# A change to a kernel

A Trainium2 kernel in Tile. Each change is traced through the code before it is run; then its result is given, and at the end why.

## The inputs

From the reference program:

~~~python
D_MODEL = 1024
BATCH = 1
SEQ = 512
DEPTH = 1
N_HEADS = 16
HEAD_DIM = 64
N_KV = 4
HPG = N_HEADS // N_KV
ATTN_DIM = N_HEADS * HEAD_DIM
KV_DIM = N_KV * HEAD_DIM
CMP_BLOCK = 32
CMP_STRIDE = 16
CMP_HIDDEN = 256
SEL_BLOCK = 64
N_SEL = 16
WINDOW = 512
Q_BLOCK = 128
FORCE_BONUS = 1e4
LRU_WIDTH = 1024
LRU_BLOCKS = 16
LRU_BW = LRU_WIDTH // LRU_BLOCKS
CONV_W = 4
LRU_C = 8.0
D_FF = -(-8 * D_MODEL // 768) * 256
IN_DIM = ATTN_DIM + 6 * KV_DIM + 3 * N_HEADS + 2 * LRU_WIDTH + 2 * D_MODEL
EPS = 1e-6
DEPTH_2 = 2
CHUNK = 64
QBLK = 128
POOL_WIDTH = D_MODEL
POOL_GROUPS = 4
POOL_GROUP = POOL_WIDTH // POOL_GROUPS
POOL_WINDOWS = (2, 4, 8, 16)
DIFF_QK_DIM = 128
DIFF_V_DIM = 2 * DIFF_QK_DIM
DIFF_HEADS = D_MODEL // DIFF_V_DIM
DIFF_QK_WIDTH = DIFF_HEADS * 2 * DIFF_QK_DIM
DIFF_V_WIDTH = DIFF_HEADS * DIFF_V_DIM
ROT_DIM = DIFF_QK_DIM // 4
ROPE_THETA = 500000.0
N_BRANCHES = 2
IN_WIDTH = POOL_WIDTH + 2 * DIFF_QK_WIDTH + DIFF_V_WIDTH + N_BRANCHES * D_MODEL
def setup_inputs(seed=0):
    out = dict(first_inputs(seed))
    for name, value in second_inputs(seed + 1).items():
        if name != "x":
            out[name + "_2"] = value
    return out
def setup_inputs(seed=0):
    import zlib
    import numpy as np
    out = dict(_drawn_inputs(seed))
    spreads = {}
    factors = {'norm1_g': 4.325,
     'q_norm_g': 8.0,
     'k_norm_g': 8.0,
     'cmp_pos_k': 8.0,
     'cmp_b1_k': 8.0,
     'cmp_b2_k': 21.795,
     'cmp_b1_v': 23.353,
     'cmp_b2_v': 8.0,
     'lru_ba': 8.0,
     'lru_bi': 8.0,
     'norm2_g': 3.099,
     'norm1_g_2': 2.991,
     'q_norm_g_2': 7.037,
     'k_norm_g_2': 6.734,
     'lam_k1_2': 3.096,
     'subln_g_2': 35.154,
     'pool_scale_2': 5.596,
     'norm2_g_2': 3.45}
    for name, (base, spread) in spreads.items():
        noise = np.random.default_rng([zlib.crc32(name.encode()), seed]).standard_normal(out[name].shape)
        drawn = base * np.exp(spread * noise) if base else spread * noise
        out[name] = __import__('jax').numpy.asarray(drawn.astype(out[name].dtype))
    for name, factor in factors.items():
        out[name] = (out[name] * factor).astype(out[name].dtype)
    return out
~~~

## The kernel

This version passes the check below. Parts that the changes do not touch are left out, as marked.

~~~python
import math
from contextlib import ExitStack
import numpy as np
import concourse.bass as bass
import concourse.tile as tile
from concourse import mybir
from concourse.masks import make_identity
from concourse._compat import with_exitstack
F32 = mybir.dt.float32
F32R = mybir.dt.float32r
I32 = mybir.dt.int32
AF = mybir.ActivationFunctionType
OP = mybir.AluOpType
PSUM = bass.MemoryType.PSUM
DRAM = bass.MemoryType.DRAM
P = 128
T = 512
NT = T // P
D = 1024
KC = D // P
FF = 2816
FC = FF // P
EPS = 1e-6
BIG = 1e30
GELU_C = math.sqrt(2.0 / math.pi)
SLOPES = [float(s) for s in np.power(2.0, -8.0 * np.arange(1, 17) / 16).astype(np.float32)]
COLS = {}
ROWS = {}
def _layout(table, items):
    o = 0
    for name, n in items:
        table[name] = (o, n)
        o += n
    return o
NCOL = _layout(COLS, [
    ("g1", 8), ("g2", 8), ("cw", 32), ("cb", 8), ("ba", 8), ("bi", 8), ("lam", 8),
    ("posk", 16), ("posv", 16),
    ("g1_0", 8), ("g1_1", 8), ("g2_0", 8), ("g2_1", 8), ("sub_0", 2), ("sub_1", 2), ("ps_0", 8), ("ps_1", 8),
])
NROW = _layout(ROWS, [
    ("qg", 64), ("kg", 192), ("b2k", 64), ("b2v", 64),
    ("qg_0", 128), ("qg_1", 128), ("kg_0", 128), ("kg_1", 128),
])
POOL_W = (2, 4, 8, 16)
class Piece:
    def __init__(self, ap, n=1024, name=""):
        self.ap = ap
        self.name = name
        self.n = n
        self.f = self.H = self.L = None
class Prog:
    def __init__(self):
        self.steps = []
    def add(self, fn, pieces=()):
        self.steps.append((list(pieces), fn))
class HL:
    __slots__ = ("H", "L")
    def __init__(self, H, L):
        self.H = H
        self.L = L
@with_exitstack
def two_blocks(ctx: ExitStack, tc: tile.TileContext, I, out, dbg=None, upto=None, on_step=None):
    nc = tc.nc
    PE, ACT, DVE, POOL, SP = nc.tensor, nc.scalar, nc.vector, nc.gpsimd, nc.sync
    const = ctx.enter_context(tc.tile_pool(name="const", bufs=1))
    slots = ctx.enter_context(tc.tile_pool(name="slots", bufs=1))
    wpool = ctx.enter_context(tc.tile_pool(name="wpool", bufs=1))
    tmp = ctx.enter_context(tc.tile_pool(name="tmp", bufs=1))
    psum = ctx.enter_context(tc.tile_pool(name="psum", bufs=1, space=PSUM))
    dram = ctx.enter_context(tc.tile_pool(name="dram", bufs=1, space=DRAM))
    NS = 70
    uid = [0]
    def nm(s):
        uid[0] += 1
        return f"{s}{uid[0]}"
    def slot(dt=F32, n=512):
        return slots.tile([P, n], dt, tag="s" if n == 512 else "s2", name=nm("s"), bufs=NS if n == 512 else 1)
    def tp(shape, dt=F32, tag="tmp", bufs=2):
        return tmp.tile(shape, dt, tag=tag, name=nm(tag), bufs=bufs)
    def bank(tag, bufs, shape=(P, 512), dt=F32):
        return psum.tile(list(shape), dt, tag=tag, name=nm(tag), bufs=bufs)
    def gbank(shape=(P, 512)):
        return bank("g", 3, shape)
    def sbank(shape=(P, 512)):
        return bank("s", 2, shape)
    def tbank(shape=(P, 512)):
        return bank("t", 2, shape)
    def obank(shape=(P, 512)):
        return bank("o", 1, shape)
    def f32(ap):
        return ap.bitcast(F32)
    def mm(o, l, r, start, stop):
        PE.matmul(o, l, r, start=start, stop=stop, skip_group_check=True)
    def tt(o, a, b, op, eng=None):
        (eng or DVE).tensor_tensor(o, a, b, op)
    def stt(o, a, s, b, op0, op1):
        DVE.scalar_tensor_tensor(o, a, s, b, op0=op0, op1=op1)
    def ts(o, a, s1, op0, s2=None, op1=None):
        if op1 is None:
            DVE.tensor_scalar(o, a, s1, None, op0=op0)
        else:
            DVE.tensor_scalar(o, a, s1, s2, op0=op0, op1=op1)
    def act(o, a, f, **kw):
        ACT.activation(o, a, f, **kw)
    def rsqrt(o, v, n):
        t = tp([P, n], tag="rq", bufs=2)
        DVE.tensor_scalar(t.bitcast(I32), v.bitcast(I32), 1, None, op0=OP.logical_shift_right)
        DVE.tensor_scalar(o.bitcast(I32), t.bitcast(I32), -1.0, float(0x5F3759DF), op0=OP.mult, op1=OP.add)
        for _ in range(3):
            tt(t, o, o, OP.mult)
            stt(t, t, -0.5, v, OP.mult, OP.mult)
            stt(o, t, 1.5, o, OP.add, OP.mult)
    def split(o, src, eng=None):
        act(o.H, src, AF.Copy)
        tt(o.L, src, f32(o.H), OP.subtract, eng)
    def dump(name, ap):
        if dbg is not None and name in dbg:
            SP.dma_start(dbg[name], ap)
    cols = const.tile([P, NCOL], F32, name="cols")
    SP.dma_start(cols, I["cols"])
    rows = const.tile([P, NROW], F32, name="rows")
    def col(name, i=0):
        o, _ = COLS[name]
        return cols[:, o + i:o + i + 1]
    def row(name, a=0, n=None):
        o, m = ROWS[name]
        return rows[:, o + a:o + a + (n or m)]
    ident = const.tile([P, P], F32, name="ident")
    make_identity(nc, ident)
    ones = const.tile([P, P], F32, name="ones")
    POOL.memset(ones, 1.0)
    def load(name, shape):
        t = const.tile(list(shape), F32, name=name)
        SP.dma_start(t, I[name])
        return t
    WF, WH = 3, 3
    stream = []
    state = {"dma": 0, "split": 0, "cur": 0}
    def w_dma(upto_i):
        while state["dma"] < min(upto_i, len(stream)):
            p = stream[state["dma"]]
            p.f = wpool.tile([P, 1024], F32, tag="wf", name=nm("wf"), bufs=WF)
            SP.dma_start(p.f[:, :p.n], p.ap)
            state["dma"] += 1
    def w_split(upto_i, pool_l=False):
        while state["split"] < min(upto_i, len(stream)):
            i = state["split"]
            w_dma(i + 1)
            p = stream[i]
            h = wpool.tile([P, 1024], F32R, tag="wh", name=nm("wh"), bufs=WH)
            act(h[:, :p.n], p.f[:, :p.n], AF.Copy)
            l = wpool.tile([P, 1024], F32R, tag="wl", name=nm("wl"), bufs=WH)
            tt(l[:, :p.n], p.f[:, :p.n], f32(h)[:, :p.n], OP.subtract, POOL if pool_l else DVE)
            p.H, p.L = h, l
            state["split"] += 1
    prog = Prog()
    mode = {"pool_l": False}
    def emit():
        stream.clear()
        for pieces, _ in prog.steps:
            stream.extend(pieces)
        for n, (pieces, fn) in enumerate(prog.steps):
            if on_step:
                on_step(n, pieces[0].name if pieces else fn.__qualname__.split(".")[-1] if "lambda" not in fn.__qualname__ else
                        "L" + str(fn.__code__.co_firstlineno))
            if pieces:
                w_split(state["cur"] + len(pieces), mode["pool_l"])
                state["cur"] += len(pieces)
            fn()
            if pieces:
                for p in pieces:
                    p.f = p.H = p.L = None
                w_dma(state["cur"] + WF - 1)
                w_split(state["cur"] + 2, mode["pool_l"])
    def fm_blocks(ps, piece, blocks, first, last):
        n = len(blocks)
        for i, (b, x) in enumerate(blocks):
            c = slice(b * P, (b + 1) * P)
            mm(ps, piece.H[:, c], x.H, first and i == 0, False)
            mm(ps, piece.H[:, c], x.L, False, False)
            mm(ps, piece.L[:, c], x.H, False, last and i == n - 1)
    def fm_unit(piece, xs, evac):
        def fn():
            ps = gbank()
            fm_blocks(ps, piece, list(enumerate(xs)), True, True)
            evac(ps)
        prog.add(fn, [piece])
    def fm_pair(pa, pb, xs, ea, eb, between=None):
        def fn():
            x = list(enumerate(xs))
            a, b = gbank(), gbank()
            fm_blocks(a, pa, x[:-1], True, False)
            fm_blocks(b, pb, x[:-1], True, False)
            fm_blocks(a, pa, x[-1:], False, True)
            fm_blocks(b, pb, x[-1:], False, True)
            if between:
                between()
            ea(a)
            eb(b)
        prog.add(fn, [pa, pb])
    def tm_unit(p0, p1, xs, part, last=None):
        W = {}
        def half(h):
            def fn():
                if h == 0:
                    W[0], W[1] = (p0.H, p0.L), (p1.H, p1.L)
                ps = gbank((P, 2, 256))
                for k in range(KC):
                    wH, wL = W[k // 4]
                    x = xs[k]
                    w = slice((k % 4) * 256, (k % 4 + 1) * 256)
                    for e in range(2):
                        t = 2 * h + e
                        c = slice(t * P, (t + 1) * P)
                        mm(ps[:, e, :], x.H[:, c], wH[:, w], k == 0 and e == 0, False)
                        mm(ps[:, e, :], x.H[:, c], wL[:, w], False, False)
                        mm(ps[:, e, :], x.L[:, c], wH[:, w], False, k == KC - 1 and e == 1)
                part(h, ps)
                if h == 1:
                    W.clear()
                    if last:
                        last()
            return fn
        return [lambda: prog.add(half(0), [p0, p1]), lambda: prog.add(half(1))]
    class Norm:
        pass
    def norm_begin():
        n = Norm()
        n.acc = None
        n.count = 0
        return n
    def scaled(x, gain):
        o = HL(slot(F32R), slot(F32R))
        act(o.H, x, AF.Copy, scale=gain)
        stt(o.L, x, gain, f32(o.H), OP.mult, OP.subtract)
        return o
    def norm_tile(n, k, x, gain):
        o = scaled(x, gain)
        if n.acc is None:
            n.acc = slot()
            tt(n.acc, x, x, OP.mult, POOL)
# ... lines 242 to 250 left out
    def tok_rstd(accs, width):
        ps = tbank()
        for t in range(NT):
            for i, a in enumerate(accs):
                mm(ps[:, t:t + 1], a[:, t * P:(t + 1) * P], ones[:, 0:1], i == 0, i == len(accs) - 1)
        v = tp([P, NT], tag="rv", bufs=2)
        ts(v, ps[:, :NT], 1.0 / width, OP.mult, EPS, OP.add)
        r = tp([P, NT], tag="rt", bufs=2)
        rsqrt(r, v, NT)
        return r
    def tok_bcast(r):
        ps = tbank()
        d = slot()
        for t in range(NT):
            c = slice(t * P, (t + 1) * P)
            ts(d[:, c], ident, r[:, t:t + 1], OP.mult)
            mm(ps[:, c], ones, d[:, c], True, True)
        o = slot()
        act(o, ps, AF.Copy)
        return o
    def norm_end(n):
        n.r = tok_rstd(n.acc if isinstance(n.acc, list) else [n.acc], D)
        n.bc = tok_bcast(n.r)
    def transpose(o, i):
        PE.transpose(o, i, ident)
    xs = [None] * KC
    X = [None] * KC
# ... lines 278 to 299 left out
    S = {}
    def consts_1():
        SP.dma_start(rows, I["rows"].to_broadcast([P, NROW]))
        S["kgq"] = const.tile([P, 3, 64], F32, name="kgq")
# ... lines 304 to 324 left out
        t = [const.tile([P, 8], F32, name=f"sp{i}") for i in range(7)]
# ... lines 326 to 339 left out
        S["A"] = const.tile([P, 8], F32, name="spA")
        ts(S["A"], t[6], -4.0, OP.mult)
        S["hA"] = const.tile([P, 8], F32, name="sphA")
        ts(S["hA"], t[6], -2.0, OP.mult)
        S["hba"] = const.tile([P, 16], F32, name="hba")
        ts(S["hba"], cols[:, COLS["ba"][0]:COLS["ba"][0] + 16], 0.5, OP.mult)
    def wsrc(name, i):
        return Piece(I[name][i], name=f"{name}{i}")
    KV = {"k": [None] * 4, "v": [None] * 4}
    def cmp_unit(c, j):
        def evac(ps):
            for g, lo in ((2 * j, 0), (2 * j + 1, 64)):
                a = slot()
                tt(a[lo:lo + 64, :], ps[lo:lo + 64, :], n1.bc[lo:lo + 64, :], OP.mult)
                if lo == 0:
                    act(a[64:128, 0:511], a[0:64, 1:512], AF.Copy)
                else:
                    act(a[0:64, 1:512], a[64:128, 0:511], AF.Copy)
                KV[c][g] = a
        return wsrc("wcmp", (0 if c == "k" else 2) + j), evac
    Z = {}
    def cmp_z(c):
        pos = cols[:, COLS["pos" + c][0]:COLS["pos" + c][0] + 16]
        zf = [slot() for _ in range(4)]
        for q in range(4):
            POOL.memset(zf[q].rearrange("p (l g n) -> p l g n", l=4, g=4)[:, :, :, 31:32], 0.0)
            for g in range(4):
# ... lines 367 to 371 left out
                tt(z, s, pos[:, 4 * q:4 * q + 4, None].to_broadcast([P, 4, 31]), OP.add, POOL)
        zz = []
        for q in range(4):
            o = HL(slot(F32R), slot(F32R))
            split(o, zf[q])
            zz.append(o)
        Z[c] = zz
        KV[c] = None
    def cmp_hidden(c):
        st = {}
        for q in range(4):
            pc = wsrc("w1" + c, q)
            def fn(q=q, pc=pc):
# ... lines 385 to 394 left out
                if q == 3:
                    x1 = tp([P, 256], tag="c1")
                    tt(x1, ps, S["b1"][:, 256 * "kv".index(c):256 * "kv".index(c) + 256], OP.add)
                    S["hid" + c] = gelu2(x1, 256, "cg")
                    Z[c] = None
            prog.add(fn, [pc])
    def gelu2(x, n, tag):
        u = tp([P, n], tag=tag + "u")
        act(u, x, AF.Square)
        stt(u, u, 1.0 / 0.044715, x, OP.add, OP.mult)
        act(u, u, AF.Tanh, scale=GELU_C * 0.044715)
        stt(u, u, 1.0, x, OP.add, OP.mult)
        return u
    def cmp_out_k():
        hid = S["hidk"]
        pt = tbank((P, 2, 2 * P))
        for c in range(2):
            transpose(pt[:, c, :P], hid[:, c * P:(c + 1) * P])
        ht = tp([P, 2, P], tag="ht")
        act(ht, pt[:, :, :P], AF.Copy, scale=0.5)
        ps = tbank()
        for c in range(2):
            mm(ps[:, :64], ht[:, c, :], S["w2k"][:, c, :], c == 0, c == 1)
        kc = tp([P, 64], tag="kc")
        tt(kc, ps[:, :64], row("b2k"), OP.add)
        sq = tp([P, 64], tag="kcs")
        tt(sq, kc, kc, OP.mult)
        v = tp([P, 1], tag="kcv")
        DVE.tensor_reduce(v, sq, axis=mybir.AxisListType.X, op=OP.add)
        ts(v, v, 1.0 / 64, OP.mult, EPS, OP.add)
        r = tp([P, 1], tag="kcr")
        rsqrt(r, v, 1)
        kd = tp([P, 2, 64], tag="kd")
        for d in range(2):
            stt(kd[:, d, :], kc, r, S["kgq"][:, 0, :], OP.mult, OP.mult)
        pt = tbank()
        transpose(pt[:, :P], kd.rearrange("p a b -> p (a b)"))
        S["kcT"] = HL(const.tile([P, P], F32R, name="kcH"), const.tile([P, P], F32R, name="kcL"))
        split(S["kcT"], pt[:, :P])
    def cmp_out_v():
# ... lines 435 to 449 left out
        S["vc"] = const.tile([P, 4, P], F32R, name="vc")
        act(S["vc"][:, :, 0:64], vf, AF.Copy)
        tt(S["vc"][:, :, 64:128], vf, f32(S["vc"])[:, :, 0:64], OP.subtract)
    def nsa_gates():
# ... lines 454 to 457 left out
        for t in range(NT):
            for k in range(KC):
                mm(ps[:, t, :48], X[k][:, t * P:(t + 1) * P], wg[:, k, :], k == 0, k == KC - 1)
        hr = tp([P, NT], tag="hr", bufs=1)
        ts(hr, n1.r, 0.5, OP.mult)
        S["gate"] = const.tile([P, NT, 48], F32, name="gate")
        for t in range(NT):
            act(S["gate"][:, t, :], ps[:, t, :48], AF.Tanh, scale=hr[:, t:t + 1])
        ts(S["gate"], S["gate"], 0.5, OP.mult, 0.5, OP.add)
        for k in range(KC):
            X[k] = None
    LR = [dict() for _ in range(KC)]
    lru = [None] * KC
    m1d = [dram.tile([P, 512], F32, name=f"m1d{k}") for k in range(KC)]
    t3d = [dram.tile([P, 512], F32, name=f"t3d{k}") for k in range(KC)]
    def lru_x(k):
        def evac(ps):
            xb = slot()
            tt(xb, ps, n1.bc, OP.mult)
            xc = slot()
            cw = COLS["cw"][0] + 4 * k
            ts(xc, xb, cols[:, cw + 3:cw + 4], OP.mult, col("cb", k), OP.add)
            for j in range(3):
                d = 3 - j
                stt(xc[:, d:], xb[:, :T - d], cols[:, cw + j:cw + j + 1], xc[:, d:], OP.mult, OP.add)
            LR[k]["xc"] = xc
        return wsrc("wlx", k), evac
    def lru_g(k):
        def evac(ps):
            x = slot()
            tt(x, ps, n1.bc, OP.mult)
            g = slot()
            act(g, x, AF.Square)
            stt(g, g, 1.0 / 0.044715, x, OP.add, OP.mult)
            act(g, g, AF.Tanh, scale=GELU_C * 0.044715)
            stt(g, g, 1.0, x, OP.add, OP.mult)
            LR[k]["g"] = g
        return wsrc("wlg", k), evac
    def lru_ri(k):
        L = LR[k]
        xc = L["xc"]
        pr, pi = sbank(), sbank()
        mm(pr, S["bd"][0, k // 4][:, k % 4, :], xc, True, True)
        mm(pi, S["bd"][1, k // 4][:, k % 4, :], xc, True, True)
        t1 = slot()
        act(t1, pr, AF.Tanh, scale=0.5, bias=S["hba"][:, k:k + 1])
        t2 = slot()
        act(t2, pi, AF.Tanh, scale=0.5, bias=S["hba"][:, 8 + k:9 + k])
        stt(xc, t2, 1.0, xc, OP.add, OP.mult)
        v0 = slot()
        act(v0, t1, AF.Exp, scale=S["A"][:, k:k + 1], bias=S["A"][:, k:k + 1])
        th = slot()
        act(th, t1, AF.Tanh, scale=S["hA"][:, k:k + 1], bias=S["hA"][:, k:k + 1])
        ts(v0, v0, 0.5, OP.mult, 0.5, OP.add)
        p = slot()
        stt(p, th, 1.0, v0, OP.subtract, OP.mult)
        stt(v0, p, 2.0, v0, OP.add, OP.mult)
        a = slot()
        stt(a, th, 1.0, v0, OP.add, OP.mult)
        tt(xc, xc, v0, OP.mult, POOL)
        L["th"], L["a"] = th, a
    def lru_sqrt(ks):
        for k in ks:
            act(LR[k]["th"], LR[k]["th"], AF.Sqrt, scale=-1.0)
    def lru_scan(k):
        L = LR[k]
        tt(L["xc"], L["xc"], L["th"], OP.mult, POOL)
        h = slot()
        DVE.tensor_tensor_scan(h, L["a"], L["xc"], 0.0, op0=OP.mult, op1=OP.add)
        stt(h, h, 0.5, L["g"], OP.mult, OP.mult)
        if k == 0:
            dump("lru0", h)
        lru[k] = HL(slot(F32R), slot(F32R))
        split(lru[k], h)
        LR[k] = None
    mg1 = [None] * KC
    def gate_t(store, name, k):
        def evac(ps):
            z = slot()
            tt(z, ps, n1.bc, OP.mult)
            store[k] = slot()
            act(store[k], z, AF.Tanh, scale=0.5)
        return wsrc(name, k), evac
    def mg1_unit(k):
        piece, ev = gate_t(mg1, "wmg1", k)
        def evac(ps):
            ev(ps)
            SP.dma_start(t3d[k], mg1[k])
        return piece, evac
    def o_lru(k):
        def evac(ps):
            m = slot()
            SP.dma_start(m, t3d[k])
            stt(m, m, 1.0, ps, OP.add, OP.mult)
            SP.dma_start(m1d[k], m)
        return wsrc("wol", k), evac
    QT, KT, VT = {}, {}, {}
    def heads_norm(zs, n, width, hs=None):
        sq = tp([P, NT * n, width], tag="hsq", bufs=1)
        act(sq, zs, AF.Square)
        ss = tp([P, NT * n], tag="hss")
        DVE.tensor_reduce(ss, sq, axis=mybir.AxisListType.X, op=OP.add)
        ts(ss, ss, 1.0 / width, OP.mult, EPS, OP.add)
        r = tp([P, NT * n], tag="hr_")
        rsqrt(r, ss, NT * n)
        return r
    def tok_evac(nrm, shape):
        zz = []
        def part(h, ps):
            if h == 0:
                zz.append(tp([P, NT, *shape], tag="zs", bufs=1))
            for e in range(2):
                t = 2 * h + e
                act(zz[0][:, t].rearrange("p a b -> p (a b)"), ps[:, e, :], AF.Copy, scale=nrm.r[:, t:t + 1])
        return part, zz
    def q_unit(g):
        part, zz = tok_evac(n1, (4, 64))
        def evac():
            zs = zz.pop()
            z3 = zs.rearrange("p t h d -> p (t h) d")
            r = heads_norm(z3, 4, 64)
            rr = r.rearrange("p (t h) -> p t h", t=NT)
            tt(rr, rr, S["hs"][:, None, 4 * g:4 * g + 4].to_broadcast([P, NT, 4]), OP.mult)
            tt(z3, z3, r[:, :, None].to_broadcast([P, 16, 64]), OP.mult)
            S["zq", g] = zs
        def tail():
            zs = S.pop(("zq", g))
            for hp in range(2):
                pt = tbank()
                for t in range(NT):
                    transpose(pt[:, t * P:(t + 1) * P], zs[:, t, 2 * hp:2 * hp + 2, :].rearrange("p a b -> p (a b)"))
                for e in range(2):
                    q = slot(F32R)
                    lo = 64 * e
                    act(q[0:64, :], pt[lo:lo + 64, :], AF.Copy)
                    tt(q[64:128, :], pt[lo:lo + 64, :], f32(q)[0:64, :], OP.subtract)
                    QT[4 * g + 2 * hp + e] = q
        return [wsrc("wq", 2 * g), wsrc("wq", 2 * g + 1)], part, evac, tail
    def kv_unit(g):
        part, zz = tok_evac(n1, (4, 64))
        def evac():
            zs = zz.pop()
            sq = tp([P, NT, 2, 64], tag="hsq", bufs=1)
            act(sq, zs[:, :, 0:2, :], AF.Square)
            ss = tp([P, NT * 2], tag="hss")
            DVE.tensor_reduce(ss, sq.rearrange("p t c d -> p (t c) d"), axis=mybir.AxisListType.X, op=OP.add)
            ts(ss, ss, 1.0 / 64, OP.mult, EPS, OP.add)
            r = tp([P, NT, 2], tag="hr_")
            rsqrt(r.rearrange("p t c -> p (t c)"), ss, NT * 2)
            kd = tp([P, NT, 2, 2, 64], tag="hsq", bufs=1)
            for c in range(2):
                tt(zs[:, :, c, :], zs[:, :, c, :], r[:, :, c:c + 1].to_broadcast([P, NT, 64]), OP.mult)
                for d in range(2):
                    tt(kd[:, :, c, d, :], zs[:, :, c, :],
                       S["kgq"][:, c + 1:c + 2, :].to_broadcast([P, NT, 64]), OP.mult)
            S["kd", g] = kd
            vs = []
            for c in range(2):
                v = slot(F32R)
                vv = v.rearrange("p (t e d) -> p t e d", t=NT, e=2)
                act(vv[:, :, 0, :], zs[:, :, 2 + c, :], AF.Copy)
                tt(vv[:, :, 1, :], zs[:, :, 2 + c, :], f32(vv)[:, :, 0, :], OP.subtract)
                vs.append(v)
            VT[g] = vs
        def tail():
            kd = S.pop(("kd", g))
            ks = []
            for c in range(2):
                pt = tbank()
                for t in range(NT):
                    transpose(pt[:, t * P:(t + 1) * P], kd[:, t, c].rearrange("p a b -> p (a b)"))
                o = HL(slot(F32R), slot(F32R))
                split(o, pt)
                ks.append(o)
            KT[g] = ks
        return [wsrc("wkv", 2 * g), wsrc("wkv", 2 * g + 1)], part, evac, tail
    PC = {}
    def cmp_scores(g):
        ps = sbank((P, NT, 4, 32))
        for i in range(NT):
            for hl in range(4):
                q = QT[4 * g + hl][:, i * P:(i + 1) * P]
                mm(ps[:, i, hl, :], q, S["kcT"].H[:, 32 * g:32 * g + 32], True, False)
                mm(ps[:, i, hl, :], q, S["kcT"].L[:, 32 * g:32 * g + 32], False, True)
        s = slot().rearrange("p (i h n) -> p i h n", i=NT, h=4)
        for hl in range(4):
            tt(s[:, :, hl, :], ps[:, :, hl, :], S["Dc"], OP.add)
        tt(s, s, S["sl"][:, None, 4 * g:4 * g + 4, None].to_broadcast([P, NT, 4, 32]), OP.mult)
        m = tp([P, NT, 4], tag="cm")
        DVE.tensor_reduce(m, s, axis=mybir.AxisListType.X, op=OP.max)
        ts(m, m, -1e25, OP.max)
        tt(s, s, m[:, :, :, None].to_broadcast([P, NT, 4, 32]), OP.subtract)
        act(s, s, AF.Exp)
        c = tp([P, NT, 4], tag="cs")
        DVE.tensor_reduce(c, s, axis=mybir.AxisListType.X, op=OP.add)
        ts(c, c, 1e-30, OP.max)
        DVE.reciprocal(c, c)
        gt = S["gate"].rearrange("p t (h b) -> p t h b", b=3)[:, :, 4 * g:4 * g + 4, 0]
        tt(c, c, gt, OP.mult)
        tt(s, s, c[:, :, :, None].to_broadcast([P, NT, 4, 32]), OP.mult)
        PC[g] = s
    def cmp_probs(g):
        s = PC[g]
        pt = tbank()
        for i in range(NT):
            transpose(pt[:, i * P:(i + 1) * P], s[:, i].rearrange("p a b -> p (a b)"))
        o = HL(slot(F32R), slot(F32R))
        split(o, pt)
        PC[g] = o
    PR, PTT = {}, {}
    def pcols(pr, i, a=0, b=None):
        t, o = ((pr[1], 0), (pr[2], 0), (pr[1], 128), (pr[0], 0))[i]
        return t[:, o + a:o + ((i + 1) * P if b is None else b)]
    def sc_group(h, br, tiles):
        g = h // 4
        key = (h, br)
        if key not in PR:
            PR[key] = ([slot(), slot(), slot()], tp([P, NT], tag="pm", bufs=3), tp([P, NT], tag="psm", bufs=3))
        pr, mx, sm = PR[key]
        ps = sbank()
        o = 0
        where = []
        for i in tiles:
# ... lines 681 to 684 left out
            mm(ps[:, o:o + n2], q, KT[g][br].L[:, :n2], False, True)
            where.append((i, n, o))
            o += n
        for i, n, o in where:
# ... lines 689 to 694 left out
    def sc_scale(h, br):
        pr, mx, sm = PR[h, br]
        c = tp([P, NT], tag="pc", bufs=2)
        DVE.reciprocal(c, sm)
        gt = S["gate"].rearrange("p t (h b) -> p t h b", b=3)[:, :, h, 1 + br]
        tt(c, c, gt, OP.mult)
        for i in range(NT):
            p = pcols(pr, i)
            if i >= 2:
                act(p, p, AF.Copy, scale=c[:, i:i + 1])
            else:
                ts(p, p, c[:, i:i + 1], OP.mult)
    def p_transpose(key, store, pr, grp):
        pt = tbank()
        js = ((0,), (1,), (2, 3))[grp]
        o = 0
        for j in js:
            for i in range(j, NT):
                transpose(pt[:, o:o + P], pcols(pr, i, j * P, (j + 1) * P))
                o += P
        t = HL(slot(F32R), slot(F32R))
        act(t.H[:, :o], pt[:, :o], AF.Copy)
        tt(t.L[:, :o], pt[:, :o], f32(t.H)[:, :o], OP.subtract)
        store.setdefault(key, []).append(t)
    def pt_cols(ts_, j):
        if j == 0:
            return ts_[0].H[:, :512], ts_[0].L[:, :512], 0
        if j == 1:
            return ts_[1].H[:, :384], ts_[1].L[:, :384], 128
        if j == 2:
            return ts_[2].H[:, :256], ts_[2].L[:, :256], 256
        return ts_[2].H[:, 256:384], ts_[2].L[:, 256:384], 384
    OB = {}
    attn = [None] * KC
    of = {}
# ... lines 730 to 758 left out
    def attn_split(k):
        attn[k] = HL(slot(F32R), slot(F32R))
        split(attn[k], of.pop(k))
    def chain(units):
        for u in units:
            fm_unit(u[0], xs, u[1])
    def tm_add(u):
        for f in tm_unit(u[0][0], u[0][1], xs, u[1], u[2]):
            f()
# ... lines 768 to 804 left out
    NSEQ = len(seq)
    fill = {}
    def at(n, f):
        fill.setdefault(n, []).append(f)
    for k in range(KC):
        u = o_lru(k)
        at(WOL[k], lambda u=u: fm_unit(u[0], lru, u[1]))
# ... lines 812 to 820 left out
        at(a, lambda u=u: fm_unit(u[0], xs, u[1]))
# ... lines 822 to 838 left out
        def second():
            if b:
                p_transpose(b, PTT, PR[b][0], 2)
                del PR[b]
            if a:
                sc_scale(*a)
# ... lines 845 to 855 left out
    def load_res():
        for k in range(KC):
            x1[k] = slot()
            SP.dma_start(x1[k], I["xT"][k])
        S["m1"] = [None] * KC
        for k in range(KC):
            S["m1"][k] = slot()
            SP.dma_start(S["m1"][k], m1d[k])
    def o_attn(k):
        def evac(ps):
            m = slot()
            stt(m, mg0[k], 1.0, ps, OP.add, OP.mult)
            tt(m, m, S["m1"][k], OP.add)
            merged[k] = HL(slot(F32R), slot(F32R))
            act(merged[k].H, m, AF.Copy, scale=0.5)
            stt(merged[k].L, m, 0.5, f32(merged[k].H), OP.mult, OP.subtract)
            mg0[k] = S["m1"][k] = None
        return wsrc("woa", k), evac
# ... lines 874 to 883 left out
    def residual(ps, k, norm, store, gname):
        tt(x1[k], ps, x1[k], OP.add)
        if norm is not None:
            store[k] = norm_tile(norm, k, x1[k], col(gname, k))
    def out_proj(name, src, norm, store, gname):
        def ev(k):
            return lambda ps: residual(ps, k, norm, store, gname)
        fm_pair(wsrc(name, 0), wsrc(name, 1), src, ev(0), ev(1))
        for k in range(2, KC):
            fm_unit(wsrc(name, k), src, ev(k))
# ... lines 894 to 896 left out
        def ev_gate(n):
            def evac(ps):
                z = slot()
                tt(z, ps, norm.bc, OP.mult)
                t = slot()
                act(t, z, AF.Tanh, scale=0.5)
                stt(t, t, 1.0, z, OP.add, OP.mult)
                tt(t, t, norm.bc, OP.mult, POOL)
                tg[n] = t
            return evac
        def ev_up(n):
            def evac(ps):
                f = slot()
                stt(f, ps, 0.5, tg.pop(n), OP.mult, OP.mult)
                hid[n] = HL(slot(F32R), slot(F32R))
                split(hid[n], f)
            return evac
# ... lines 914 to 937 left out
    def dump_x(name):
        def fn():
            if dbg is not None and name in dbg:
                for k in range(KC):
                    SP.dma_start(dbg[name][k], x1[k])
        prog.add(fn)
# ... lines 944 to 953 left out
    def consts_2():
# ... lines 955 to 959 left out
        for l in range(2):
# ... lines 961 to 963 left out
            tt(pr, lm[:, 0:2], lm[:, 2:4], OP.mult)
            e = tp([P, 2], tag="lme", bufs=1)
            DVE.tensor_reduce(e, pr, axis=mybir.AxisListType.X, op=OP.add)
            act(e, e, AF.Exp)
            S["lam", l] = const.tile([P, 1], F32, name=f"lamb{l}")
# ... lines 969 to 971 left out
            S["sub", l] = const.tile([P, 2], F32, name=f"sub{l}")
            o = COLS[f"sub_{l}"][0]
            ts(S["sub", l], cols[:, o:o + 2], 1.0 - li, OP.mult)
    def layer(l):
        nrm, X2 = nb[l], xb[l]
        mrg = [None] * KC
        A = [dict() for _ in range(4)]
        sc = 128.0 ** -0.5
        def qk_unit(h, which):
            w = ("wq2", "wk2")[which]
            part, zz = tok_evac(nrm, (2, P))
            def evac():
                zs = zz.pop()
                z3 = zs.rearrange("p t h d -> p (t h) d")
                r = heads_norm(z3, 2, 128)
                tt(z3, z3, r[:, :, None].to_broadcast([P, 8, P]), OP.mult)
                tt(z3, z3, row(("qg_%d", "kg_%d")[which] % l)[:, None, :].to_broadcast([P, 8, P]), OP.mult)
                cs = S["cos"][:, :, None, :].to_broadcast([P, NT, 2, 32])
                sn = S["sin"][:, :, None, :].to_broadcast([P, NT, 2, 32])
                z = zs[:, :, :, 0:32]
                m = slot().rearrange("p (t c d) -> p t c d", t=NT, c=2)
                tt(m[:, :, :, 32:48], z[:, :, :, 16:32], sn[:, :, :, 0:16], OP.mult)
                tt(m[:, :, :, 48:64], z[:, :, :, 0:16], sn[:, :, :, 16:32], OP.mult)
                tt(m[:, :, :, 0:32], z, cs, OP.mult)
                tt(z, m[:, :, :, 0:32], m[:, :, :, 32:64], OP.add)
                A[h]["z", which] = zs
            def tail():
                zs = A[h].pop(("z", which))
                o = []
                for c in range(2):
                    pt = tbank()
                    for t in range(NT):
                        transpose(pt[:, t * P:(t + 1) * P], zs[:, t, c, :])
                    x = HL(slot(F32R), slot(F32R))
                    split(x, pt)
                    o.append(x)
                A[h][which] = o
            return [wsrc(f"{w}_{l}", 2 * h), wsrc(f"{w}_{l}", 2 * h + 1)], part, evac, tail
        def v_unit(h):
            def part(b, ps):
                v = HL(slot(F32R), slot(F32R))
                A[h].setdefault("v", []).append(v)
                for e in range(2):
                    t = 2 * b + e
                    c = slice(e * 256, e * 256 + 256)
                    act(v.H[:, c], ps[:, e, :], AF.Copy, scale=nrm.r[:, t:t + 1])
                    stt(v.L[:, c], ps[:, e, :], nrm.r[:, t:t + 1], f32(v.H)[:, c], OP.mult, OP.subtract)
            return [wsrc(f"wv2_{l}", 2 * h), wsrc(f"wv2_{l}", 2 * h + 1)], part, None
        def u_unit(k):
            gi, w = k // 2, POOL_W[k // 2]
            def evac(ps):
# ... lines 1023 to 1036 left out
                split(o, f)
                A[gi]["pool"].append(o)
            return wsrc(f"wu2_{l}", k), evac
        def g_unit(k, which):
            def evac(ps):
                z = slot()
                tt(z, ps, nrm.bc, OP.mult)
                t = slot()
                act(t, z, AF.Tanh, scale=0.5)
                A[k // 2]["g", which, k % 2] = t
            return wsrc(("wga2_%d", "wgb2_%d")[which] % l, k), evac
        def pool_unit(gi):
            piece = Piece(I[f"wp2_{l}"][gi], 512, f"wp2_{l}{gi}")
            def fn():
                xs_ = A[gi].pop("pool")
                for n in range(2):
                    ps = gbank()
                    for k in range(2):
                        c = slice(k * 256 + n * P, k * 256 + (n + 1) * P)
                        mm(ps, piece.H[:, c], xs_[k].H, k == 0, False)
                        mm(ps, piece.H[:, c], xs_[k].L, False, False)
                        mm(ps, piece.L[:, c], xs_[k].H, False, k == 1)
                    t = A[gi]["g", 0, n]
                    ts(t, t, 1.0, OP.add)
                    stt(t, ps, col(f"ps_{l}", 2 * gi + n), t, OP.mult, OP.mult)
            prog.add(fn, [piece])
        def scores(h, c, tiles):
            st = A[h]
            if ("P", c) not in st:
                st["P", c] = ([slot(), slot(), slot()], tp([P, NT], tag="pm", bufs=3), tp([P, NT], tag="psm", bufs=3))
            pr, mx, smm = st["P", c]
            ps = sbank()
            q, k = st[0][c], st[1][c]
            o = 0
            where = []
            for i in tiles:
                n = (i + 1) * P
                n2 = max(n, 256)
                t = slice(i * P, (i + 1) * P)
                mm(ps[:, o:o + n2], q.H[:, t], k.H[:, :n2], True, False)
                mm(ps[:, o:o + n2], q.H[:, t], k.L[:, :n2], False, False)
                mm(ps[:, o:o + n2], q.L[:, t], k.H[:, :n2], False, True)
                where.append((i, n, o))
                o += n
            for i, n, o in where:
                p = pcols(pr, i)
                DVE.tensor_tensor_reduce(p, ps[:, o:o + n], S["M2"][:, 384 - 128 * i:512], -sc, 3.0e38,
                                         OP.add, OP.min, mx[:, i:i + 1])
            for i, n, o in where:
                p = pcols(pr, i)
                act(p, p, AF.Exp, scale=-1.0, bias=mx[:, i:i + 1], accum_out=smm[:, i:i + 1])
        def combine(h):
            st = A[h]
            p0, _, s0 = st["P", 0]
            p1, _, s1 = st["P", 1]
            c = tp([P, 2, NT], tag="c2")
            DVE.reciprocal(c[:, 0], s0)
            DVE.reciprocal(c[:, 1], s1)
            ts(c[:, 1], c[:, 1], S["lam", l], OP.mult)
            for i in range(NT):
                a = pcols(p0, i)
                b = pcols(p1, i)
                ts(b, b, c[:, 1, i:i + 1], OP.mult)
                stt(a, a, c[:, 0, i:i + 1], b, OP.mult, OP.subtract)
        def transposes(h, grp):
            p_transpose("pt", A[h], A[h]["P", 0][0], grp)
        def pv2(h, f):
            st = A[h]
            o = obank()
            for j in range(NT):
                v = st["v"][j // 2]
                c = slice((j % 2) * 256 + f * P, (j % 2) * 256 + (f + 1) * P)
                H, L, q0 = pt_cols(st["pt"], j)
                mm(o[:, q0:], v.H[:, c], H, j == 0, False)
                mm(o[:, q0:], v.H[:, c], L, False, False)
                mm(o[:, q0:], v.L[:, c], H, False, j == NT - 1)
            x = slot()
            act(x, o, AF.Copy)
            sq = slot()
            act(sq, o, AF.Square)
            st["o", f] = (x, sq)
            if f == 1:
                for kk in ("pt", "v", 0, 1, ("P", 0), ("P", 1)):
                    st.pop(kk)
        def sub_r(h):
            st = A[h]
            acc = st["o", 0][1]
            tt(acc, acc, st["o", 1][1], OP.add)
            st["r"] = tok_rstd([acc], 256)
        def sub_b(h):
            st = A[h]
            bc = tok_bcast(st["r"])
            for f in range(2):
                x, _ = st.pop(("o", f))
                stt(x, x, S["sub", l][:, f:f + 1], bc, OP.mult, OP.mult)
                t = st.pop(("g", 1, f))
                stt(x, t, 1.0, x, OP.add, OP.mult)
                p = st.pop(("g", 0, f))
                tt(x, x, p, OP.add)
                k = 2 * h + f
                mrg[k] = HL(slot(F32R), slot(F32R))
                act(mrg[k].H, x, AF.Copy, scale=0.5)
                stt(mrg[k].L, x, 0.5, f32(mrg[k].H), OP.mult, OP.subtract)
        qk = [[qk_unit(h, w) for w in range(2)] for h in range(4)]
        vv = [v_unit(h) for h in range(4)]
        def fm(u):
            return [lambda: fm_unit(u[0], X2, u[1])]
        def addf(f):
            return [lambda: prog.add(f)]
        def tm(u, tail=None):
            return tm_unit(u[0][0], u[0][1], X2, u[1], u[2])
        a, b = u_unit(0), u_unit(1)
        fm_pair(a[0], b[0], X2, a[1], b[1], between=lambda: norm_end(nrm))
        def qkv(h):
            return (tm(qk[h][0]) + tm(qk[h][1]) + tm(vv[h]) + addf(qk[h][0][3]) + addf(qk[h][1][3]))
        def uab(h, u=True):
            r = []
            if u:
                r += fm(u_unit(2 * h)) + fm(u_unit(2 * h + 1))
            r += fm(g_unit(2 * h, 0)) + fm(g_unit(2 * h + 1, 0))
            r += [lambda: pool_unit(h)]
            r += fm(g_unit(2 * h, 1)) + fm(g_unit(2 * h + 1, 1))
            return r
        def attn_steps(h):
            return [
                lambda: (scores(h, 0, (3,)), scores(h, 0, (0, 2))),
                lambda: (scores(h, 0, (1,)), scores(h, 1, (3,))),
                lambda: (scores(h, 1, (0, 2)), scores(h, 1, (1,))),
                lambda: combine(h),
                lambda: (transposes(h, 0), transposes(h, 1)),
                lambda: transposes(h, 2),
                lambda: pv2(h, 0),
                lambda: pv2(h, 1),
                lambda: sub_r(h),
                lambda: sub_b(h),
            ]
        def weave(units, steps):
            n = max(1, len(units))
            done = 0
            for i, u in enumerate(units):
                u()
                want = (i + 1) * len(steps) // n
                while done < want:
                    prog.add(steps[done])
                    done += 1
            for s in steps[done:]:
                prog.add(s)
        weave(qkv(0), [])
        weave(uab(0, False) + qkv(1), attn_steps(0))
        weave(uab(1) + qkv(2), attn_steps(1))
        weave(qkv(3) + uab(2), attn_steps(2))
        weave(uab(3), attn_steps(3))
        out_proj(f"wo2_{l}", mrg, nb2[l], xfb[l], f"g2_{l}")
        dump_x(f"xc{l}")
        ffn((f"wg2_{l}", f"wu2f_{l}", f"wd2_{l}"), xfb[l], nb2[l],
            nb[1] if l == 0 else None, xb[1] if l == 0 else None, "g1_1")
        dump_x(f"xd{l}")
    layer(0)
    layer(1)
    def store():
        for k in range(KC):
            SP.dma_start(out[k], x1[k])
    prog.add(store)
    if upto:
        prog.steps = prog.steps[:upto]
    emit()
def _fm(w):
    k, n = w.shape
    return w.reshape(k // P, P, n // P, P).transpose(2, 1, 0, 3).reshape(n // P, P, k)
def _tm(w):
    n = w.shape[1]
    return w.reshape(2, 4, P, n // 256, 256).transpose(3, 0, 2, 1, 4).reshape(n // 128, P, 1024)
def _down(w):
    b = w.reshape(FC, P, KC, P).transpose(2, 0, 1, 3).reshape(FC, 8, P, P)
    return b.transpose(0, 2, 1, 3).reshape(FC, P, 1024)
def _cols(v):
    return v.reshape(-1, P).T
def _consts():
    p = np.arange(P)[:, None]
    u = np.arange(512)[None, :] - 384
    dt = np.where(p - u >= 0, -(p - u).astype(np.float32), np.float32(-BIG)).astype(np.float32)
    t = (np.arange(NT)[None, :, None] * P + np.arange(P)[:, None, None])
    n = np.arange(32)[None, None, :]
    dc = t - (16 * n + 31)
    dc = np.where((dc >= 0) & (n < 31), -dc.astype(np.float32), np.float32(-BIG)).astype(np.float32)
    m2 = np.zeros((P, 512), np.float32)
    m2[:64, 448:] = -BIG
    pos = np.arange(T, dtype=np.float32)
    inv_freq = (500000.0 ** (-np.arange(0, 32, 2, dtype=np.float64) / 32)).astype(np.float32)
    ang = (pos[:, None] * inv_freq[None, :]).astype(np.float32).astype(np.float64)
    cos = np.cos(ang).astype(np.float32).reshape(NT, P, 16).transpose(1, 0, 2)
    sin = np.sin(ang).astype(np.float32).reshape(NT, P, 16).transpose(1, 0, 2)
    cos, sin = np.concatenate([cos, cos], axis=2), np.concatenate([-sin, sin], axis=2)
    inv = np.stack([1.0 / np.minimum(np.arange(16) + 1.0, w) for w in POOL_W]).astype(np.float32)
    sl = np.array(SLOPES, np.float64)
    return {
        "Dtab": dt, "Dctab": dc, "M2tab": m2, "cos": cos, "sin": sin,
        "inv": np.broadcast_to(inv[None], (P, 4, 16)),
        "hstab": np.broadcast_to((0.125 / sl).astype(np.float32)[None], (P, 16)),
        "sltab": np.broadcast_to(sl.astype(np.float32)[None], (P, 16)),
    }
def _prepare(inputs):
    a = {k: np.asarray(v) for k, v in inputs.items()}
    o = dict(_consts())
    o["xT"] = a["x"][0].T.reshape(KC, P, T)
    w = a["w_in"][0]
    q, kv, gs, lx, lg, m0, m1 = np.split(w, np.cumsum([1024, 1536, 48, 1024, 1024, 1024]), axis=1)
    kv = kv.reshape(D, 6, 4, 64)
    o["wq"] = _tm(q)
    o["wkv"] = _tm(kv[:, [2, 4, 3, 5]].transpose(0, 2, 1, 3).reshape(D, 1024))
    o["wcmp"] = _fm(kv[:, [0, 1]].reshape(D, 512))
    o["wgs"] = gs.reshape(KC, P, 48).transpose(1, 0, 2)
    o["wlx"], o["wlg"], o["wmg0"], o["wmg1"] = _fm(lx), _fm(lg), _fm(m0), _fm(m1)
    o["woa"], o["wol"], o["wo"] = _fm(a["w_o_attn"][0]), _fm(a["w_o_lru"][0]), _fm(a["w_out"][0])
    o["wg"], o["wu"], o["wd"] = _fm(a["w_gate"][0]), _fm(a["w_up"][0]), _down(a["w_down"][0])
    for c in "kv":
        o["w1" + c] = (a["cmp_w1_" + c][0].reshape(4, 4, P, 256).transpose(0, 2, 1, 3).reshape(4, P, 1024))
        o["w2" + c] = a["cmp_w2_" + c][0].reshape(2, P, 64).transpose(1, 0, 2)
    for n in ("wa", "wi"):
        o[n] = a["lru_" + n][0].reshape(KC, 2, 64, 64).transpose(1, 2, 0, 3)
    cols = {
        "g1": _cols(a["norm1_g"][0]), "g2": _cols(a["norm2_g"][0]),
        "cw": a["conv_w"][0][:, 0].reshape(4, KC, P).transpose(2, 1, 0).reshape(P, 32),
        "cb": _cols(a["conv_b"][0]), "ba": _cols(a["lru_ba"][0]), "bi": _cols(a["lru_bi"][0]),
        "lam": _cols(a["lru_lambda"][0]),
        "posk": a["cmp_pos_k"][0].reshape(16, P).T, "posv": a["cmp_pos_v"][0].reshape(16, P).T,
    }
    rows = {
        "qg": a["q_norm_g"][0], "kg": a["k_norm_g"][0].reshape(-1),
        "b2k": a["cmp_b2_k"][0], "b2v": a["cmp_b2_v"][0],
    }
    o["b1"] = np.concatenate([a["cmp_b1_k"][0], a["cmp_b1_v"][0]])[None]
    lam4 = np.stack([a["lam_q1_2"], a["lam_q2_2"], a["lam_k1_2"], a["lam_k2_2"]], axis=1)
    o["lam4"] = lam4[:, None]
    for l in range(2):
        u, q, k, v, ga, gb = np.split(a["w_in_2"][l], 6, axis=1)
        o[f"wu2_{l}"], o[f"wga2_{l}"], o[f"wgb2_{l}"] = _fm(u), _fm(ga), _fm(gb)
        o[f"wq2_{l}"], o[f"wk2_{l}"], o[f"wv2_{l}"] = _tm(q), _tm(k), _tm(v)
        o[f"wp2_{l}"] = a["pool_w_2"][l].reshape(4, 2, P, 256).transpose(0, 2, 1, 3).reshape(4, P, 512)
        o[f"wo2_{l}"] = _fm(a["w_out_2"][l])
        g, up = np.split(a["w_ffn_in_2"][l], 2, axis=1)
        o[f"wg2_{l}"], o[f"wu2f_{l}"], o[f"wd2_{l}"] = _fm(g), _fm(up), _down(a["w_ffn_out_2"][l])
        cols[f"g1_{l}"], cols[f"g2_{l}"] = _cols(a["norm1_g_2"][l]), _cols(a["norm2_g_2"][l])
        cols[f"sub_{l}"], cols[f"ps_{l}"] = _cols(a["subln_g_2"][l]), _cols(a["pool_scale_2"][l])
        rows[f"qg_{l}"], rows[f"kg_{l}"] = a["q_norm_g_2"][l], a["k_norm_g_2"][l]
    o["cols"] = np.concatenate([cols[n] for n in COLS], axis=1)
    o["rows"] = np.concatenate([rows[n] for n in ROWS])[None]
    return {k: np.ascontiguousarray(v) for k, v in o.items()}
def kernel(**inputs):
    import concourse.bacc as _bacc
    from concourse.bass_utils import run_bass_kernel_spmd as _run
    arrays = _prepare(inputs)
    nc = _bacc.Bacc("TRN2", target_bir_lowering=False, num_devices=1)
    aps = {k: nc.dram_tensor("in_" + k, v.shape, mybir.dt.from_np(v.dtype), kind="ExternalInput").ap()
           for k, v in arrays.items()}
    out = nc.dram_tensor("out_0_dram", (KC, P, T), F32, kind="ExternalOutput").ap()
# ... lines 1293 to 1298 left out
~~~

## The check

Each version is built for the chip and then run in the instruction-level simulator with its race detector on. The run must end, and the outputs must be finite and agree with the reference within bounds. A version can fail by a data race, a semaphore race, a deadlock, NaN or inf, wrong values, a read of memory that it has not written, or a refusal by the build. The simulator fills memory that was never written with NaN and refuses most reads of bytes that still belong to an earlier tile. Tile gives a tile its slot at its first write; tiles of one tag take their slots in the order in which the code first writes them, while other ready work may be reordered; a deadlock over slots is found when the kernel is built. The race detector takes semaphore waits and drains, with what follows from them, as order. Queue order serves between TensorE's matmuls and transposes, except in the row-tile case below; on another engine it does not order a compute instruction's write after an earlier compute instruction's read, whatever the distance. It also counts as data races, when nothing orders them, two engines on one PSUM bank and 32-partition quadrant, reads included; two matmuls from different row tiles of one tiling mode into one bank and quadrant; and two Pool instructions in which different Q7 cores both read or both write the same 16 partitions, the cores being counted from each operand's start partition. A wait on an engine's compute instruction covers its earlier compute instructions. Most reads of SBUF or PSUM bytes last written under another tensor's name are refused, padding included.

## Change 1, to the kernel above

~~~diff
--- before.py
+++ after.py
@@ -133,7 +133,7 @@
         t = const.tile(list(shape), F32, name=name)
         SP.dma_start(t, I[name])
         return t
-    WF, WH = 3, 3
+    WF, WH = 2, 3
     stream = []
     state = {"dma": 0, "split": 0, "cur": 0}
     def w_dma(upto_i):
@@ -565,7 +565,7 @@
         zz = []
         def part(h, ps):
             if h == 0:
-                zz.append(tp([P, NT, *shape], tag="zs", bufs=1))
+                zz.append(tp([P, NT, *shape], tag="zs", bufs=2))
             for e in range(2):
                 t = 2 * h + e
                 act(zz[0][:, t].rearrange("p a b -> p (a b)"), ps[:, e, :], AF.Copy, scale=nrm.r[:, t:t + 1])
@@ -1159,9 +1159,12 @@
             return r
         def attn_steps(h):
             return [
-                lambda: (scores(h, 0, (3,)), scores(h, 0, (0, 2))),
-                lambda: (scores(h, 0, (1,)), scores(h, 1, (3,))),
-                lambda: (scores(h, 1, (0, 2)), scores(h, 1, (1,))),
+                lambda: scores(h, 0, (3,)),
+                lambda: scores(h, 0, (0, 2)),
+                lambda: scores(h, 0, (1,)),
+                lambda: scores(h, 1, (3,)),
+                lambda: scores(h, 1, (0, 2)),
+                lambda: scores(h, 1, (1,)),
                 lambda: combine(h),
                 lambda: (transposes(h, 0), transposes(h, 1)),
                 lambda: transposes(h, 2),
@@ -1181,8 +1184,8 @@
                     done += 1
             for s in steps[done:]:
                 prog.add(s)
-        weave(qkv(0), [])
-        weave(uab(0, False) + qkv(1), attn_steps(0))
+        weave(tm(qk[0][0]) + tm(qk[0][1]) + tm(vv[0]) + addf(qk[0][0][3]) + fm(g_unit(0, 0)) + addf(qk[0][1][3]), [])
+        weave(uab(0, False)[1:] + qkv(1), attn_steps(0))
         weave(uab(1) + qkv(2), attn_steps(1))
         weave(qkv(3) + uab(2), attn_steps(2))
         weave(uab(3), attn_steps(3))
~~~

### Trace

Step 1. The hunks.
- Hunk 1: `WF` 3 to 2; tag "wf" in `wpool` ([128, 1024] fp32, 4096 B per partition) loses a slot, and `w_dma(state["cur"] + WF - 1)` changes its bound.
- Hunk 2: tag "zs" in `tmp` goes from 1 to 2 slots, for `q_unit`, `kv_unit` and `qk_unit`.
- Hunk 3: the three paired `scores` steps become six; `attn_steps` has 13 entries, so `weave` places them differently. Touches PSUM tags "s", "t", "o", "g", tags "pm"/"psm" (3 slots), "hsq", "rq", and slot tag "s" (70 slots).
- Hunk 4: `g_unit(0, 0)` moves between the two tails of head 0; `uab(0, False)[1:]` drops it from the second weave.

Step 2. Can two "wf" slots deadlock? After a step with `cur` = c, `w_dma(c + 1)` runs, then `w_split(c + 2)`. The previous step already split up to at least c, and with one-piece steps up to c+1. `w_split` calls `w_dma(i + 1)` and then at once traces both readers of `p.f`: `act(h..., p.f, AF.Copy)` and `tt(l..., p.f, f32(h)...)`.
- Start: the left-out `start` step already traces DMA 0, 1 and 2; the two-piece step gives split 0, split 1; c=2; `w_dma(3)` does nothing; DMA 2 needs the slot of piece 0, whose readers are traced after it but do not depend on it. Then split 2, DMA 3 (slot of piece 1), split 3.
- Middle, one piece, c=10: dma and split both stand at 11; `w_dma(11)` does nothing; `w_split(12)` gives DMA 11 and split 11.
- End: `min(upto_i, len(stream))` caps both.

After the start, DMA i waits on split i-2, traced earlier. "wh"/"wl" keep 3 slots and the same split schedule. No cycle arises here; only prefetch depth is lost.

Step 3. Space. "zs" is [P, 4, 4, 64] or [P, 4, 2, 128] fp32, 1024 elements, 4096 B. One more "zs" slot adds 4096 B and one fewer "wf" slot removes 4096 B. The net is zero, and PSUM stays at 3+2+2+1 = 8 banks.

Step 4. Does the second "zs" slot expose unwritten bytes? `part` writes `zz[0][:, t]` for t = 0, 1 at h=0 and t = 2, 3 at h=1; `last()` runs the evac only after `part(1, ps)`. All four t are written under the new tile's name before `heads_norm` reads it. In `qkv(h)` the q tile stays live until its tail while the k tile is written; two slots now hold both directly. The next head's q tile needs the slot of this head's q tile, whose tail comes earlier in program order. The lines that order `q_unit`/`kv_unit` are left out; an extra slot removes a wait and adds none.

Step 5. Hunk 4. `uab(0, False)` is [g(0,0), g(1,0), pool_unit(0), g(0,1), g(1,1)]; `[1:]` removes exactly g(0,0), so it runs once. Its evac reads `nrm.bc`, set by `norm_end(nrm)` in the earlier `fm_pair`. It stores `A[0]["g", 0, 0]`, which `pool_unit(0)` reads later as `A[gi]["g", 0, n]`. The `Piece` enters `stream` through `prog.steps`, so the weight order follows the new step order. The first list has 9 units and no steps.

Step 6. The second weave: 4 + 8 = 12 units, 13 steps, want = (i+1)·13//12 = 1, 2, ..., 11, 13. Step s_i follows unit i, and s11, s12 follow unit 11.
- s0 to s5 (`scores` of head 0) need `st[0]`, `st[1]`, set by the tails in the first weave.
- s6 `combine` follows all six; s7, s8 append groups 0, 1, 2 in order; s9, s10 `pv2` need `st["v"]` from `vv[0]`.
- s12 `sub_b(0)` pops ("g",1,f) from units 2, 3 and ("g",0,f) from g(0,0) and unit 0, after `pool_unit` at unit 1.

Every key exists when it is popped.

Step 7. The third weave: `uab(1)` has 7 units, `qkv(2)` 8, n=15, want = 0,1,2,3,4,5,6,6,7,8,9,10,11,12,13. `sub_b(1)` comes after unit 14, long after units 2 to 6 made the gates. Head 1's tails were units 10, 11 of the previous weave. The fourth weave has `qkv(3)` + `uab(2)`, also n=15: `sub_r(2)` after unit 13, `sub_b(2)` after unit 14, which is `g_unit(5, 1)`, storing `A[2]["g", 1, 1]` just in time; `pool_unit(2)` is unit 12. The last weave has n=7, want = 1,3,5,7,9,11,13: `sub_b(3)` follows unit 6, `g_unit(7, 1)`. All four heads close.

Step 8. Steps now fall between the halves of a `tm_unit`, for example s4 between units 4 and 5 of the second weave. Does `half(1)` lose its weights? `W[0], W[1]` hold H and L from `half(0)`. After `half(0)`, `w_split(cur + 2)` allocates two more "wh" tiles with two live and 3 slots, so the second one waits for p0's release, which needs the matmuls of `half(1)`. That split is an ACT and a DVE (or POOL) instruction traced before the inserted `scores` step. If it blocked those queues, `half(1)` needs only a "g" bank and its own operands, and TensorE would first meet the `scores` matmuls, needing an "s" bank freed by earlier DVE reads. Slots are given at first write and other ready work may be reordered, so the blocked split is deferred. Its release depends on `half(1)` matmuls, which depend on no later "wh" tile. The dependency graph has no cycle.

Step 9. PSUM in `scores`. Each call takes its own `sbank()`, exactly as many calls as before. For (0, 2): tile 0 writes columns 0:256, o=128, tile 2 writes 128:512 with start set. The Trainium skill, "PSUM — Partial Sum Buffer", states that a first matmul clears the bank's bits but not data, and that matmuls finish in program order; tile 0's group is complete, and its read of 0:128 is intact. The body is unchanged. A bank is released by its `tensor_tensor_reduce` readers in the same call, so two slots rotate freely. "pm"/"psm": head h takes two of three slots; head h+1's second tile needs the slot of head h's second or first tile, last read in `combine(h)`, which is earlier.

Step 10. Slot tag "s", 70 slots. Does the new placement raise the peak? Moving g(0,0) earlier holds one tile t across the k tail; at that point head 0's probabilities (6 slots) do not exist yet, so the count is below the second weave's. With 13 steps the P tiles start one or two units earlier relative to their end and `combine` falls later. Second weave, around unit 10: X2 16, x1 8, head 0 v 4, PT 6, P up to 6, gates 4, head 1 v 4, q 4, plus q/k of head 0 already released after s5, about 52 to 56. Fourth weave near unit 10: X2 16, x1 8, mrg 8, head 2 v 4, PT 6, P 6, head 3 q/k 8 and v 4, pool 4 with temporaries, about 64 to 66, though p1 frees after `combine` and p0 after s8 (unit 10). Before the change `pv2(2, 1)` ran after unit 11; now after unit 12, adding one or two gate tiles while v and PT (10) are still live and P is free: 16+8+8+10+12+4+2+2 = 62 plus temporaries. The `u_unit` temporaries and other long-lived slots are in left-out lines, so the total is not exact; the printed lines stay under 70.

Step 11. Weighing. No hunk adds an instruction or operand; all waits are generated from tile dependencies, arithmetic per tile is unchanged. The one possible fault is a slot deadlock on tag "s" at build in the fourth weave, and the count of step 10 stays under `NS = 70`. The riskiest new access is `sub_b(2)` popping ("g", 1, 1), closed by `want = (i + 1) * len(steps) // n` reaching 13 only after unit 14. The forecast is a pass.

Verdict before the run: it passes the check (chance of passing: 85 in 100).

### Result

The version passed the check.

## Why change 1 passed

A near version deadlocked:

~~~text
DeadlockException: Deadlock detected!
Tile zs1956_10206 (needed by I-10207, InstActivation from kernel.py::104) is waiting for a slot of tag 'zs' of pool 'tmp' (bufs=1); all of that tag's slots are held by zs1940_10049.
Tile wh1983_10389 (needed by I-10390, InstActivation from kernel.py::104) is waiting for a slot of tag 'wh' of pool 'wpool' (bufs=3); all of that tag's slots are held by wh1959_10213, wh1961_10217, wh1981_10385.
Tile wf2049_10707 (needed by I-10708, InstDMACopy from kernel.py::143) is waiting for a slot of tag 'wf' of pool 'wpool' (bufs=3); all of that tag's slots are held by wf1980_10383, wf2027_10614, wf2037_10661.
[cut]
~~~

From that version to this one:

~~~diff
--- before.py
+++ after.py
@@ -134,5 +134,5 @@
         SP.dma_start(t, I[name])
         return t
-    WF, WH = 3, 3
+    WF, WH = 2, 3
     stream = []
     state = {"dma": 0, "split": 0, "cur": 0}
@@ -566,5 +566,5 @@
         def part(h, ps):
             if h == 0:
-                zz.append(tp([P, NT, *shape], tag="zs", bufs=1))
+                zz.append(tp([P, NT, *shape], tag="zs", bufs=2))
             for e in range(2):
                 t = 2 * h + e
~~~

The weak place is tag "zs". `qkv(h)` traces the q tail after the k unit, so with `bufs=1` the k tile gets a slot only if the tail's transposes run early. They need both "t" banks, since the tail's `split(x, pt)` writes "s" slots after k's `m = slot()`, which is computed from the k tile. The deciding rule is the check's, that tiles of one tag are first written in code order.

In the original kernel no "t" tile is traced between k's `half(1)` and the q tail. With 13 steps, `transposes(0, 0)` and `transposes(0, 1)` follow unit 7 of the second weave (k's `half(1)`), ahead of the tail at unit 10. Each `p_transpose` holds a "t" bank until its `HL(slot(F32R), slot(F32R))` is written, behind `m`. The cycle: k "zs", q tail, "t", "s" order, `m`, k "zs".

The message fits: zs1956_10206 waits on zs1940_10049, likely the k and q tiles of one head. The "t" link is not in the printed part; the "wh" and "wf" waits likely follow from it.

`tp([P, NT, *shape], tag="zs", bufs=2)` gives the k tile its own slot and cuts the cycle. The two-slot "zs" without the other printed edit: not run.

On a chip. No chip run of this version is shown, and a pass in the simulator leaves that open.

The trace in hindsight. Right outcome, cause only partly reached. Step 4 ("two slots now hold both directly") decides it, but was never tied to the moved `transposes` steps and the "t" banks.

Step 8, "Steps now fall between the halves": not new; the original second weave put `combine` after unit 5 (6·10//13 = 4), between q's halves.

Step 11, "riskiest new access is `sub_b(2)`": its place is unchanged; originally `want` also reached 10 only at unit 14 (14·10//15 = 9).

Step 9, "last read in `combine(h)`": true of "psm" only; "pm" is last read by the `AF.Exp` activation inside `scores`.

Step 10, "adding one or two gate tiles": false. Unit 12 of the fourth weave is `pool_unit(2)`, which takes no "s" slot, so moving `pv2(2, 1)` from after unit 11 to after unit 12 adds no gate tile.

Step 11, "The one possible fault is a slot deadlock on tag "s"": too narrow; the near version shows that the same new step order deadlocks over "zs" when that tag has one slot.

Step 10's total rested on left-out `u_unit` lines, step 4 partly on the left-out `q_unit`/`kv_unit` ordering. The pass settles both doubts for the build: 70 "s" slots suffice.

To carry over. When steps are re-woven in a Tile kernel where a one-slot tag is released only by code traced after the next tile's write, list every tile allocated between the two. Check whether any of them takes a slot the releasing code needs while its own release queues, in tag order, behind a tile computed from the waiting one.
